# A change to a kernel

A Trainium2 kernel in Tile for eight cores. Each change is traced through the code before it is run; then its result is given, and at the end why.

## The inputs

From the reference program:

~~~python
D_MODEL = 2048
BATCH = 1
SEQ = 512
DEPTH = 1
A_HEADS = 6
A_DK = 128
A_DV = 128
A_CHUNK = 64
B_HEADS = 6
B_DH = 128
B_LATENT = 256
IDX_HEADS = 16
IDX_DIM = 64
TOPK_MAX = 256
Q_BLOCK = 128
C_GROUPS = 4
C_DIM = 128
C_CHUNK = 128
REL_BUCKETS = 32
REL_MAX_DIST = 128
D_FF = 5632
CONV_W = 3
EPS = 1e-6
A_WK = A_HEADS * A_DK
A_WV = A_HEADS * A_DV
B_W = B_HEADS * B_DH
C_W = C_GROUPS * C_DIM
D_MIX = A_WV + B_W + C_W
IN_SIZES = (A_WK, A_WK, A_WV, A_WV, B_W, B_LATENT, IDX_HEADS * IDX_DIM, IDX_DIM, IDX_HEADS, 2 * C_W)
D_IN = A_WK * 2 + A_WV * 2 + B_W + B_LATENT + IDX_HEADS * IDX_DIM + IDX_DIM + IDX_HEADS + 2 * C_W
kernel_name = "hymba_style_hgrn2_dsa_gmlp_trunk"
_first_inputs = setup_float32
_narrow_inputs = setup_float32
~~~

The reference program's inputs, by name, type and shape, before any split over the cores:

~~~text
x: bfloat16 [1, 512, 2048]
norm_mix: bfloat16 [1, 2048]
w_in: bfloat16 [1, 2048, 6224]
lower_bounds: bfloat16 [1, 768]
a_out_gain: bfloat16 [1, 128]
kv_gain: bfloat16 [1, 256]
w_uk: bfloat16 [1, 6, 256, 128]
w_uv: bfloat16 [1, 6, 256, 128]
rel_bias: bfloat16 [32, 6]
gmlp_w: bfloat16 [1, 4, 128, 128]
gmlp_b: bfloat16 [1, 4, 128]
w_out: bfloat16 [1, 2048, 2048]
norm_ffn: bfloat16 [1, 2048]
w_up: bfloat16 [1, 2048, 11264]
conv_w: bfloat16 [1, 3, 11264]
conv_b: bfloat16 [1, 11264]
w_down: bfloat16 [1, 5632, 2048]
norm_final: bfloat16 [2048]
~~~

## The kernel

This version passes the check below. Parts that the changes do not touch are left out, as marked.

~~~python
import math
import ml_dtypes
import numpy as np
import concourse.bass as bass
from concourse import mybir
from concourse.kernels.custom_comms.mesh import (
    tile_mesh_allgather_device,
    tile_mesh_alltoall_device,
)
A = mybir.AluOpType
F = mybir.ActivationFunctionType
BF = mybir.dt.bfloat16
F32 = mybir.dt.float32
FR = mybir.dt.float32r
U16 = mybir.dt.uint16
RG = [list(range(8))]
ALL = ("core_a", "core_b", "hbm")
EPS = 1e-6
NEG = -1e30
def input_shard_spec():
    return {
        "w_out": (None, None, ALL),
        "w_down": (None, ALL, None),
        "norm_ffn": (None, ALL),
        "norm_final": (ALL,),
        "gmlp_w": (None, ("core_a", "core_b"), None, None),
        "gmlp_b": (None, ("core_a", "core_b"), None),
    }
# ... lines 29 to 43 left out
def kernel(tc, ins, outs):
    nc = tc.nc
    V, S, G, PE, SP = nc.vector, nc.scalar, nc.gpsimd, nc.tensor, nc.sync
# ... lines 47 to 68 left out
    NC = consts.shape[1]
# ... lines 70 to 77 left out
    scr = nc.dram_tensor("toep", [7 * 1024], BF)
    NOSYNC = mybir.DependencyInfo(mybir.DependencyClass.NoSync, mybir.DependencyReason.DATA)
    SYNC = mybir.DependencyInfo(mybir.DependencyClass.Sync, mybir.DependencyReason.DATA)
    with tc.sbuf_pool(name="per", bufs=1) as per, tc.psum_pool(name="ps", bufs=1) as psp:
        def mk(pool):
            def f(shape, dt, name, bufs=None, tag=None):
                kw = {}
                if bufs:
                    kw["bufs"] = bufs
                if tag:
                    kw["tag"] = tag
                return pool.tile(shape, dt, name=name, **kw)
            return f
        P = mk(per)
        queue = []
        def ld(out_, in_, depth=3, after=None, order=True):
            i = SP.dma_start(out=out_, in_=in_)
            if order and queue:
                tc.add_manual_dep(i.ins, queue[-1].ins.name, NOSYNC, reason="order")
            if depth and len(queue) >= depth:
                tc.add_manual_dep(i.ins, queue[-depth].ins.name, SYNC, reason="pace")
            if after is not None:
                tc.add_manual_dep(i.ins, after.ins.name, SYNC, reason="pace")
            queue.append(i)
        def mm(name="mm"):
            return psp.tile([128, 512], F32, name=name, tag="mm", bufs=6)
        def trb(shape=(128, 2, 512), dt=BF):
            return psp.tile(list(shape), dt, name="trb", tag="tr", bufs=2)
        def ag(out_, in_, pat, stream):
            tile_mesh_allgather_device(tc, out_, in_, pat, replica_groups=RG, stream=stream)
        cst = P([128, NC], BF, "cst_sb")
        S.dma_start(out=cst[:, 0:128], in_=c_dram[:, 0:128])
# ... lines 110 to 117 left out
        V.memset(half[:], -0.5)
        epsc = P([128, 1], F32, "epsc")
        V.memset(epsc[:], EPS)
        wout = P([128, 16, 256], BF, "wout")
        wupA = P([128, 2, 8, 512], BF, "wupA")
# ... lines 123 to 126 left out
        gfp = P([128, 2], F32, "gfp")
        gfin = P([128, 256], F32, "gfin")
        cw = P([128, 12, 4], F32, "cw")
        with tc.sbuf_pool(name="p1", bufs=1) as p1:
            Q = mk(p1)
            def W4(shape, name, dt=BF):
                return Q(shape, dt, name, tag="w4", bufs=8)
            def T2(name, dt=F32):
                return Q([128, 512], dt, name, tag="t2", bufs=6)
            def T1(name):
                return Q([128, 512], BF, name, tag="t1", bufs=4)
            wz = T1("wz")
            V.memset(wz[:], 0.0)
            wj = T1("wj")
            S.activation(wj[:], wz[:], F.Square)
            wm = mm("wm")
            for i in range(9):
# ... lines 144 to 153 left out
            def ldx(c):
                ld(xs[c][:], xr[:, :, c * 512:(c + 1) * 512], 0)
# ... lines 156 to 164 left out
            def ldA(j, after=None):
                off = pid * 128 + c6 * pid * 256 + c6 * 768 + (768 * j - c6 * (640 * j))
                off = off.with_bounds(min_val=0, max_val=3840)
                wA[j] = W4([128, 16, 128], f"wA{j}")
                for q in range(2):
                    ld(wA[j][:, 8 * q:8 * q + 8], win[:, 8 * q:8 * q + 8, bass.ds(off, 128)], after=after if q == 0 else None)
# ... lines 171 to 184 left out
            iqr = Q([128, 8, 64], FR, "iqr")
            order = tc.manual_schedule(engines={mybir.EngineType.PE})
            order.__enter__()
            xg = {}
            tps = {}
            def tpose(c, kk):
                tps[c, kk] = trb()
                for k2 in range(2):
                    for t in range(4):
                        PE.transpose(tps[c, kk][:, k2, t * 128:t * 128 + 128],
                                     xs[c][:, t, (kk * 2 + k2) * 128:(kk * 2 + k2 + 1) * 128], idb)
            def tevac(c, kk):
                tp = tps[c, kk]
                if kk == 0:
                    xg[c] = Q([128, 4, 512], FR, f"xg{c}", tag="w8", bufs=2)
                for k2 in range(2):
                    kl = kk * 2 + k2
                    k = c * 4 + kl
                    if kk == 0:
                        S.activation(xg[c][:, kl, :], tp[:, k2, :], F.Copy, scale=gk[:, k:k + 1])
                    else:
                        V.tensor_scalar(xg[c][:, kl, :], tp[:, k2, :], gk[:, k:k + 1], None, op0=A.mult)
            def tposes(c, kk):
                tpose(c, kk)
                tevac(c, kk)
            def iqmm(c, kk):
                for kl in (kk * 2, kk * 2 + 1):
                    k = c * 4 + kl
                    PE.matmul(iq_ps[:], lhsT=widr[:, k, 0:128], rhs=xg[c][:, kl, :], start=k == 0, stop=k == 15)
# ... lines 214 to 223 left out
            def xcopies(c):
                V.tensor_copy(xm[:, c * 4:c * 4 + 4, :], xg[c][:, :, bass.ds(pid * 64, 64)])
                if c < 3:
                    i = G.tensor_copy(xT[c][:, 0:2, :], xg[c][:, 0:2, :])
                    tc.add_manual_dep(i.ins, wcast.ins.name, NOSYNC, reason="order")
                    S.copy(xT[c][:, 2, :], xg[c][:, 2, :])
                    V.tensor_copy(xT[c][:, 3, :], xg[c][:, 3, :])
            def ikmm(c):
                for k in range(c * 4, c * 4 + 4):
                    PE.matmul(ik_ps[0:64, 0:80], lhsT=xm[:, k, :], rhs=widr[:, k, 128:208], start=k == 0, stop=k == 15)
# ... lines 234 to 246 left out
            for i in range(4):
                S.activation(T1("jk4")[0:64, :], xmy[:, i * 512:i * 512 + 512], F.Square, accum_out=ss4[0:64, i:i + 1])
            rstd = Q([128, 1], F32, "rstd")
            V.tensor_reduce(rstd[0:64, :], ss4[0:64, :], mybir.AxisListType.X, A.add)
            V.tensor_copy(rstd[64:128, :], rstd[0:64, :])
            V.tensor_scalar(rstd[:], rstd[:], 1.0 / 2048, EPS, op0=A.mult, op1=A.add)
            ipow = G.tensor_tensor(rstd[:], rstd[:], half[:, 0:1], A.pow)
            dg = Q([64, 64], F32, "dg")
# ... lines 255 to 280 left out
            ld(wckv[:, 0:8], win[:, 0:8, 3840:4096], 0)
            bias = Q([128, 3, 512], BF, "bias")
            vis = Q([128, 512], BF, "vis")
            for h in range(2):
# ... lines 285 to 298 left out
            ikT = Q([128, 8, 64], FR, "ikT")
            ag(ikT[:], ag1s[:], "R p f -> S p R f", "a")
            rss = Q([128, 64], F32, "rss")
            gate = V.tensor_copy(rss[:], tp2[:])
            rsb = Q([128, 512], F32, "rsb")
            ag(rsb[:].rearrange("p (a b) -> p a b", a=8), rss[:], "R p f -> S p R f", "c")
            V.tensor_copy(xT[3][:, 0:2, :], xg[3][:, 0:2, :])
            S.copy(xT[3][:, 2:4, :], xg[3][:, 2:4, :])
# ... lines 307 to 313 left out
            tc.add_manual_dep(i.ins, ipow.ins.name, NOSYNC, reason="order")
            def proj_mm(j, t=None, k0=0, k1=16):
                t = t or mm("pj")
                for k in range(k0, k1):
                    PE.matmul(t[:], lhsT=wA[j][:, k, :], rhs=xT[k // 4][:, k % 4, :], start=k == 0, stop=k == 15)
                return t
            def proj_evac(t, dst):
                raw = T2("raw")
                S.copy(raw[:], t[:])
                return G.tensor_tensor(dst, raw[:], rsb[:], A.mult)
            def proj(j, dst):
                proj_evac(proj_mm(j), dst)
# ... lines 326 to 331 left out
            tc.no_sync_barrier()
            order2 = tc.manual_schedule(engines={mybir.EngineType.DVE})
            order2.__enter__()
            V.tensor_copy(bd[0:64, :, 0:64], iqr[0:64])
# ... lines 336 to 338 left out
            def relmm(r):
                rps[r] = mm("rp")
                PE.matmul(rps[r][:], lhsT=bd[:, r, :], rhs=ikT[:], start=True, stop=True)
            for r in range(3):
                relmm(r)
            for r in range(8):
# ... lines 345 to 351 left out
                if r + 3 < 8:
                    relmm(r + 3)
                PE.matmul(sc_ps[:], lhsT=W2[:, r, :], rhs=rl[:], start=r == 0, stop=False)
            PE.matmul(sc_ps[:], lhsT=idb, rhs=vis[:], start=False, stop=True)
            wk = Q([128, 256], F32, "wk")
            V.tensor_copy(wk[0:64, :], sc_ps[0:64, 0:256])
# ... lines 358 to 371 left out
            V.tensor_tensor(oth[:], oth[:], srt[:], A.min)
            V.tensor_reduce(thr[:], oth[:], mybir.AxisListType.X, A.max)
            madd = Q([128, 512], BF, "madd")
            last = V.tensor_scalar(madd[:], sc[:], thr[:], NEG, op0=A.is_lt, op1=A.mult)
# ... lines 376 to 381 left out
            for h in range(2):
                off = (pid * -64 + (448 + 1024 * h)).with_bounds(min_val=1024 * h, max_val=1024 * h + 448)
                ld(bias[h * 64:h * 64 + 64, :, :], bass.AP(scr, off, [[1, 64], [2048, 3], [1, 512]]), 0)
            def sld(out, in_):
                tc.add_manual_dep(SP.dma_start(out=out, in_=in_).ins, queue[-1].ins.name, NOSYNC, reason="order")
# ... lines 387 to 397 left out
            ldA(3)
            mskc = Q([128, 6, 32], U16, "mskc")
            sld(out=mskc[:], in_=m_dram[:, :].rearrange("p (a b) -> p a b", a=6))
            gw = Q([128, 128], BF, "gw")
# ... lines 402 to 405 left out
            sld(out=gb[:], in_=ins["gmlp_b"][0])
            G.dma_start(out=gfin[:], in_=ins["norm_final"][:].partition_broadcast(128))
            bqb = Q([128, 16, 208], BF, "bqb", tag="wx")[:].rearrange("p a b -> p (a b)")
            bqs = bqb[:, 0:1536].rearrange("p (j n) -> p j n", j=3)
# ... lines 410 to 419 left out
            S.activation(ab[:], fF, F.Abs)
            S.activation(ab[:], ab[:], F.Exp, scale=-1.0)
            lf = T2("lf")
            G.tensor_scalar(lf[:], fF, -1.0, 0.0, op0=A.mult, op1=A.max)
            S.activation(ab[:], ab[:], F.Ln, bias=1.0)
            lfr = Q([128, 512], FR, "lfr", tag="t2", bufs=6)
            G.tensor_tensor(lfr[:], lf[:], ab[:], A.add)
            q_ps = proj_mm(0)
            ckf = Q([64, 256], F32, "ckf")
            S.activation(ckf[:], ck_ps[0:64, 0:256], F.Copy, scale=rstd[0:64, :])
            css = Q([64, 1], F32, "css")
            S.activation(T1("cj")[0:64, 0:256], ckf[:], F.Square, accum_out=css[:])
            G.tensor_tensor(ckf[:], ckf[:], kvg[0:64, :], A.mult)
            G.tensor_scalar(css[:], css[:], 1.0 / 256, EPS, op0=A.mult, op1=A.add)
            G.tensor_tensor(css[:], css[:], half[0:64, 0:1], A.pow)
            cks = Q([128, 384], BF, "cks")
            S.activation(cks[0:64, 0:256], ckf[:], F.Copy, scale=css[:])
            S.activation(cks[64:128, 0:256], ckf[:], F.Copy, scale=css[:])
            S.copy(bqs[:, 1, :], fF)
            kt = T2("kt")
            S.activation(kt[:], fF, F.Tanh, scale=-0.5)
            kk_ = Q([128, 512], BF, "kk_")
            G.tensor_scalar(kk_[:], kt[:], 0.5, 0.5, op0=A.mult, op1=A.add)
            proj_evac(q_ps, bqs[:, 0, :])
            i_ps = proj_mm(2, None, 0, 12)
# ... lines 445 to 448 left out
            ckr = Q([128, 8, 384], BF, "ckr")
            ag(ckr[:], cks[:], "R p f -> S p R f", "a")
            ctok = Q([128, 4, 256], BF, "ctok")
            cT = ckr[:, :, 256:384]
# ... lines 453 to 460 left out
            th = T2("th")
            S.activation(th[:], fQ, F.Tanh, scale=0.5)
            proj_mm(2, i_ps, 12, 16)
            iev = proj_evac(i_ps, bqs[:, 2, :])
# ... lines 465 to 467 left out
            tc.add_manual_dep(i.ins, iev.ins.name, NOSYNC, reason="order")
            G.tensor_tensor(sq[:], th[:], fQ, A.add)
            ld(wuv, wuv_d, after=iev)
            ld(xcol[:], xr[:, :, bass.ds(pid * 256, 256)])
# ... lines 472 to 481 left out
            for gu in range(2):
                src = ins["conv_w"][0, :, bass.ds(pid * 704 + 5632 * gu, 704)]
                sld(out=cwr[gu * 4:gu * 4 + 3, :], in_=src)
                sld(out=cwr[gu * 4 + 3:gu * 4 + 4, :], in_=ins["conv_b"][:, bass.ds(pid * 704 + 5632 * gu, 704)])
            def expo(terms):
                ps = mm("ex")
                jobs = [(c, cc_, m) for c in range(4) for cc_, m in terms(c)]
                for n, (c, src_c, m) in enumerate(jobs):
                    PE.matmul(ps[:, c * 128:c * 128 + 128], lhsT=lfT[:, src_c, :], rhs=m,
                              start=n == 0, stop=n == len(jobs) - 1, skip_group_check=True)
                e = T1("lve")
                S.activation(e[:], ps[:], F.Exp, scale=-1.0)
                return e
            def prod(e, h, g1, g2):
                T = Q([128, 512], BF, "lvT", bufs=3)
                v = lambda t: t[:].rearrange("p (b two h) -> p b two h", two=2, h=h)
                ev, Tv = v(e), v(T)
                i1 = g1.tensor_tensor(Tv[:, :, 0, :], ev[:, :, 0, :], v(kk_)[:, :, 0, :], A.mult)
                i2 = g2.tensor_tensor(Tv[:, :, 1, :], ev[:, :, 1, :], v(sq)[:, :, 1, :], A.mult)
                if g2 is V:
                    tc.add_manual_dep(i1.ins, last.ins.name, NOSYNC, reason="order")
                    tc.add_manual_dep(i2.ins, last.ins.name, NOSYNC, reason="order")
                return T
# ... lines 505 to 509 left out
            D = [None]
            def s256(T):
                ps = mm("lv")
                for s in range(2):
                    PE.matmul(ps[:, s * 256:s * 256 + 256], lhsT=T[:, s * 128:s * 128 + 128], rhs=T[:, 256:512], start=True, stop=True)
                S.copy(at3[:].rearrange("p a b -> p (a b)"), ps[:])
            def s128(T):
                ps = mm("lv")
                for s in range(2):
                    PE.matmul(ps[:, s * 128:s * 128 + 128], lhsT=T[:, s * 256:s * 256 + 128], rhs=T[:, s * 256 + 128:s * 256 + 256], start=True, stop=True)
                S.copy(at2[:].rearrange("p a b -> p (a b)"), ps[:, 0:256])
            def sblk(h):
                def f(T):
                    if h == 64:
                        D[0] = mm("D")
                        PE.matmul(D[0][:], lhsT=zerb, rhs=T[:], start=True, stop=False, skip_group_check=True)
                    for c in range(4):
                        for b in range(0, 128, 2 * h):
                            o = c * 128 + b
                            PE.matmul(D[0][b:b + h, o + h:o + 2 * h], lhsT=T[:, o:o + h], rhs=T[:, o + h:o + 2 * h],
                                      start=False, stop=True, skip_group_check=True)
                    if h == 32:
                        S.copy(at[:].rearrange("p a b -> p (a b)"), D[0][:])
                return f
            def ssub(n, a_, b_):
                ps = mm("lv")
                for c in range(4):
                    for j in range(4):
                        o = c * 128 + j * 32
                        PE.matmul(ps[32 * j:32 * j + 32, c * 32:c * 32 + 32], lhsT=a_[:, o:o + 32], rhs=b_[:, o:o + 32],
                                  start=True, stop=True, skip_group_check=True)
                V.copy_predicated(atc[:], mskc[:, n, :].unsqueeze(1).to_broadcast([128, 4, 32]),
                                  ps[:, 0:128].rearrange("p (a b) -> p a b", a=4))
# ... lines 543 to 551 left out
            def ex(i):
                es[i] = expo(steps[i][0])
            def pr(k, g1=None, g2=None):
                Ts[k] = prod(es[k], steps[k][1], g1 or V, g2 or V)
            def st(k):
                steps[k][2](Ts[k])
# ... lines 558 to 560 left out
            def cunit(j):
                t = mm("cj")
                for k in range(16):
                    PE.matmul(t[:, 0:256], lhsT=wc[j][:, k, :], rhs=xT[k // 4][:, k % 4, bass.ds(hsel * 256, 256)], start=k == 0, stop=k == 15)
                w_ = T2(f"cu{j}")
                f, f2 = w_[:, 0:256], w_[:, 256:512]
                i = V.tensor_tensor(f, t[:, 0:256], rsb[:, bass.ds(hsel * 256, 256)], A.mult)
                tc.add_manual_dep(i.ins, last.ins.name, NOSYNC, reason="order")
                gef[j] = (f, f2)
            def cact(j):
                f, f2 = gef[j]
                i = S.activation(f2, f, F.Square, scale=math.sqrt(0.044715))
                tc.add_manual_dep(i.ins, iql.ins.name, NOSYNC, reason="order")
                i = V.scalar_tensor_tensor(f2, f2, 1.0, f, op0=A.add, op1=A.mult)
                tc.add_manual_dep(i.ins, nmi[1 - j].ins.name, NOSYNC, reason="order")
                S.activation(f2, f2, F.Tanh, scale=math.sqrt(2.0 / math.pi))
                V.scalar_tensor_tensor(f2, f2, 1.0, f, op0=A.add, op1=A.mult)
                ge[j] = f2
            pes = {}
            nmi = []
            def logits(p):
                t = mm("lg")
                for c in range(2):
                    PE.matmul(t[:], lhsT=ql[:, c, 2 * p:2 * p + 2, :].rearrange("p a b -> p (a b)"),
                              rhs=cT[:, :, c * 64:c * 64 + 64], start=c == 0, stop=False)
                PE.matmul(t[:], lhsT=flip, rhs=bias[:, p, :], start=False, stop=True)
                nm = Q([128, 1], F32, "nm", bufs=2)
                nmi.append(V.tensor_reduce(nm[:], t[:], mybir.AxisListType.X, A.max, negate=True))
                pe = Q([128, 512], BF, "pe", bufs=3)
                sm = Q([128, 1], F32, "sm", bufs=2)
                S.activation(pe[:], t[:], F.Exp, bias=nm[:], accum_out=sm[:])
                V.reciprocal(sm[:], sm[:])
                V.tensor_scalar(pe[:], pe[:], sm[:], None, op0=A.mult)
                pes[p] = pe
            def ptr(p):
                tp = trb((128, 4, 128), BF)
                for st_ in range(4):
                    PE.transpose(tp[:, st_, :], pes[p][:, st_ * 128:st_ * 128 + 128], idb)
                (V.tensor_copy if p % 2 else S.copy)(pT[:, :, p * 128:p * 128 + 128], tp[:])
# ... lines 600 to 602 left out
            def gpart(n):
                g_ps[0] = proj_mm(3, g_ps[0], 4 * n, 4 * n + 4)
                if n == 3:
                    V.tensor_tensor(fG, g_ps[0][:], rsb[:], A.mult)
                    S.activation(th2[:], fG, F.Tanh, scale=0.5)
            th2 = T2("th2")
            ex(0)
# ... lines 610 to 612 left out
            for p in range(3):
                (G if p else V).tensor_tensor(bias[:, p, :], bias[:, p, :], madd[:], A.add)
            for h in range(0, 6, 3):
                tp = trb((128, 3, 2, 128), BF)
# ... lines 617 to 634 left out
            for c in range(2):
                t = mm("ql")
                for h in range(6):
                    PE.matmul(t[:, h * 64:h * 64 + 64], lhsT=ukT[:, h, c, :], rhs=bqr[:, h % 3, 6 + h // 3, :], start=True, stop=True)
                iql = S.activation(ql[:, c].rearrange("p a b -> p (a b)"), t[:, 0:384], F.Copy, scale=128.0 ** -0.5)
            ex(3)
            st(0)
# ... lines 642 to 664 left out
            rv = Q([128, 2], F32, "rv")
            V.tensor_scalar(rv[:], mv[:, :, 1], 4 * EPS, None, op0=A.add)
            G.tensor_tensor(rv[:], rv[:], half[:, 0:2], A.pow)
            cunit(0)
            for n in range(2):
                V.tensor_scalar(vn[:, n, :], tp[:, n, :], mv[:, n, 0:1], rv[:, n:n + 1], op0=A.subtract, op1=A.mult)
            pr(5)
            ex(6)
# ... lines 673 to 686 left out
            for n in range(2):
                PE.matmul(mx[:, n * 128:n * 128 + 128], lhsT=vn[:, n, :], rhs=gwT[:], start=n == 0, stop=False, skip_group_check=True)
                PE.matmul(mx[:, n * 128:n * 128 + 128], lhsT=onesb[0:1, :], rhs=gb[:], start=False, stop=n == 1, skip_group_check=True)
            oC = Q([128, 256], BF, "oC")
            V.scalar_tensor_tensor(oC[:], mx[:, 0:256], 0.5, ge[0], op0=A.mult, op1=A.mult)
            ag(mixC[:], oC[:], "R p f -> S p R f", "d")
            st(6)
            st(7)
# ... lines 695 to 706 left out
            for j in range(2):
                for tt in range(4):
                    PE.matmul(xps[j][:, tt * 128:tt * 128 + 128], lhsT=xcol[:, tt, j * 128:j * 128 + 128], rhs=idb, start=tt == 0, stop=False, skip_group_check=True)
            o_ps = mm("o_ps")
            first = True
            for t in range(4):
                PE.matmul(o_ps[:, t * 128:t * 128 + 128], lhsT=itok[:, t, :], rhs=at[:, t, :], start=first, stop=False, skip_group_check=True)
                first = False
            for s in range(2):
                PE.matmul(o_ps[:, s * 256 + 128:s * 256 + 256], lhsT=itok[:, 2 * s, :], rhs=at2[:, s, :], start=False, stop=False, skip_group_check=True)
            for s in range(2):
                PE.matmul(o_ps[:, 256:512], lhsT=itok[:, s, :], rhs=at3[:, s, :], start=False, stop=s == 1, skip_group_check=True)
            i = V.scalar_tensor_tensor(sg[:], th2[:], 1.0, fG, op0=A.add, op1=A.mult)
            tc.add_manual_dep(i.ins, iat.ins.name, NOSYNC, reason="order")
            t = mm("ob")
            for h in range(6):
                for c in range(2):
                    PE.matmul(t[:, h * 64:h * 64 + 64], lhsT=wuv[:, h, c, :], rhs=ol[:, c, h * 64:h * 64 + 64], start=c == 0, stop=c == 1)
            oB = Q([128, 384], BF, "oB")
            V.tensor_copy(oB[:], t[:, 0:384])
            ag(mixB[:], oB[:].rearrange("p (a b) -> p a b", a=6), "R p a f -> S p R a f", "a")
            osq = T1("osq")
            on = mm("on")
            r4 = Q([128, 4], F32, "r4")
            r4r = Q([128, 4], FR, "r4r")
            aogf = Q([128, 1], F32, "aogf")
            G.tensor_scalar(aogf[:], aog[:], 0.25 * 128 ** 0.5, None, op0=A.mult)
            og = T2("og")
            orr = mm("orr")
            oA = [T1(f"oA{h}")[:, 0:256] for h in range(2)]
            for h in range(2):
                S.activation(osq[:, h * 256:h * 256 + 256], o_ps[:, h * 256:h * 256 + 256], F.Square, scale=0.5)
            for h in range(2):
                for c in (2 * h, 2 * h + 1):
                    PE.matmul(on[:, c:c + 1], lhsT=osq[:, c * 128:c * 128 + 128], rhs=onesb[:, 0:1], start=c == 0, stop=c == 3, skip_group_check=True)
                c2 = slice(2 * h, 2 * h + 2)
                ir4 = V.tensor_scalar(r4[:, c2], on[:, c2], 128 * EPS, None, op0=A.add)
                G.tensor_tensor(r4r[:, c2], r4[:, c2], half[:, c2], A.pow)
            def xB(h, j):
                for k in range(6):
                    PE.matmul(xps[j][:, h * 256:h * 256 + 256], lhsT=wout[:, 6 + k, j * 128:j * 128 + 128], rhs=mixB[:, 4 * h:4 * h + 4, k, :],
                              start=False, stop=False, skip_group_check=True)
            def xC(h, j):
                for g in range(4):
                    PE.matmul(xps[j][:, h * 256:h * 256 + 256], lhsT=wout[:, 12 + g, j * 128:j * 128 + 128], rhs=mixC[:, 2 * g + h, :],
                              start=False, stop=False, skip_group_check=True)
            xC(0, 0)
            xC(0, 1)
            for h in range(2):
                hs = slice(h * 256, h * 256 + 256)
                iog = V.scalar_tensor_tensor(og[:, hs], o_ps[:, hs], aogf[:], sg[:, hs], op0=A.mult, op1=A.mult)
                tc.add_manual_dep(iog.ins, ir4.ins.name, NOSYNC, reason="order")
                for c in (2 * h, 2 * h + 1):
                    PE.matmul(orr[:, c * 128:c * 128 + 128], lhsT=r4r[:, c:c + 1].to_broadcast([128, 128]), rhs=idr, start=c == 0, stop=c == 3, skip_group_check=True)
                V.tensor_tensor(oA[h], og[:, hs], orr[:, hs], A.mult)
                ag(mixA[h][:], oA[h], "R p f -> S p R f", "cd"[h])
            xC(1, 0)
            xC(1, 1)
            tp = trb((128, 2), BF)
            PE.transpose(tp[:], gfr[:], idb[0:2, 0:2])
            V.tensor_copy(gfp[:], tp[:])
            tpc = trb((128, 6, 8), BF)
            for i in range(6):
                n = 128 if i < 5 else 64
                PE.transpose(tpc[0:n, i, :], cwr[:, i * 128:i * 128 + n], idb[0:8, 0:8])
            for i in range(5):
                V.tensor_copy(cw[:, 2 * i:2 * i + 2, :], tpc[:, i, :].rearrange("p (a b) -> p a b", a=2))
            V.tensor_copy(cw[0:64, 10, :], tpc[0:64, 5, 0:4])
            V.tensor_copy(cw[64:128, 10, :], tpc[0:64, 5, 4:8])
        with tc.sbuf_pool(name="p2", bufs=1, reuse_waits="tile") as p2:
            R = mk(p2)
            h2 = [R([128, 2, 8, 256], BF, f"h2_{j}") for j in range(2)]
            x2 = R([128, 2, 512], F32, "x2")
            x2h = R([128, 2, 512], BF, "x2h")
            x2l = R([128, 2, 512], BF, "x2l")
            h2s = [[R([128, 256], BF, f"h2s{j}{h}") for h in range(2)] for j in range(2)]
            sq2 = R([128, 2, 512], BF, "sq2")
            for h in range(2):
                hs = slice(h * 256, h * 256 + 256)
                for j in range(2):
                    xB(h, j)
                for j in range(2):
                    for k in range(6):
                        PE.matmul(xps[j][:, hs], lhsT=wout[:, k, j * 128:j * 128 + 128], rhs=mixA[h][:, k, :], start=False, stop=k == 5 and h == 1, skip_group_check=True)
                    V.tensor_scalar(h2s[j][h][:], xps[j][:, hs], gfp[:, j:j + 1], None, op0=A.mult)
                    ag(h2[j][:, h], h2s[j][h][:], "R p f -> S p R f", "abcd"[2 * h + j])
            for j in range(2):
                S.activation(sq2[:, j], xps[j][:], F.Square)
                S.copy(x2[:, j], xps[j][:])
            act = [R([128, 512], BF, f"act{i}") for i in range(6)]
            aT = [R([128, 514], BF, f"aT{i}") for i in range(4)]
            for a in aT:
                G.memset(a[:, 0:2], 0.0)
            na = [0]
            wupB = R([128, 2, 8, 896], BF, "wupB")
            wdn = R([128, 6, 2048], BF, "wdn")
            def load_rest(m):
                for dst, n, off in ((0, 448, 256), (512, 384, 5888), (448, 64, 6272)):
                    for j in range(2):
                        ld(wupB[:, j, :, dst:dst + n], wupr[j, :, :, bass.ds(pid * 704 + off, n)], after=m)
                for k in range(6):
                    n = 128 if k < 5 else 64
                    ld(wdn[0:n, k, :], ins["w_down"][0, k * 128:k * 128 + n, :])
                ld(wdn[64:128, 5, :], ins["w_down"][0, 640:704, :])
            def up_pass(lhs, ci):
                t = pre.pop(ci, None)
                if t is None:
                    t = mm("up")
                    for j in range(2):
                        for r in range(8):
                            PE.matmul(t[:], lhsT=lhs(j, r), rhs=h2[j][:, :, r, :], start=j == 0 and r == 0, stop=j == 1 and r == 7)
                a = aT[na[0] % 4]
                na[0] += 1
                V.tensor_tensor(a[:, 2:514], t[:], rs2[:], A.mult)
                y = R([128, 512], F32, "y", bufs=4)
                S.activation(y[:], a[:, 2:514], F.Identity, scale=cw[:, ci, 2:3], bias=cw[:, ci, 3:4])
                V.scalar_tensor_tensor(y[:], a[:, 1:513], cw[:, ci, 1:2], y[:], op0=A.mult, op1=A.add)
                V.scalar_tensor_tensor(y[:], a[:, 0:512], cw[:, ci, 0:1], y[:], op0=A.mult, op1=A.add)
                return y
            def wcol(i, gu):
                if i < 2:
                    o = gu * 256 + i * 128
                    return lambda j, r: wupA[:, j, r, o:o + 128]
                o = gu * 512 + (i - 2) * 128
                return lambda j, r: wupB[:, j, r, o:o + 128]
            np_ = 4
            cols = [(0, 0), (0, 1), (1, 0), (1, 1)]
            pre = {i: mm("up") for i in range(np_)}
            def piece(j, h):
                for i in range(np_):
                    lhs = wcol(*cols[i])
                    for r in range(8):
                        m = PE.matmul(pre[i][:, h * 256:h * 256 + 256], lhsT=lhs(j, r), rhs=h2[j][:, h, r, :],
                                      start=j == 0 and h == 0 and r == 0, stop=j == 1 and h == 1 and r == 7, skip_group_check=True)
                    if i == 0 and j == 0 and h == 0:
                        load_rest(m)
            piece(0, 0)
            st_ps = mm("st")
            for j in range(2):
                PE.matmul(st_ps[0:16, :], lhsT=selb, rhs=sq2[:, j], start=j == 0, stop=j == 1)
            sts = R([16, 512], BF, "sts")
            V.tensor_copy(sts[:], st_ps[0:16, :])
            str_ = R([128, 512], BF, "str_")
            ag(str_[:], sts[:], "R p f -> S (R p) f", "a")
            piece(1, 0)
            piece(0, 1)
            t = mm("st2")
            PE.matmul(t[:], lhsT=onesb, rhs=str_[:], start=True, stop=True)
            rs2 = R([128, 512], F32, "rs2")
            S.activation(rs2[:], t[:], F.Ln, scale=1.0 / 2048, bias=epsc[:])
            S.activation(rs2[:], rs2[:], F.Exp, scale=-0.5)
            piece(1, 1)
            order.__exit__(None, None, None)
            V.tensor_copy(x2h[:], x2[:])
            V.tensor_tensor(x2l[:], x2[:], x2h[:], A.subtract)
            for i in range(5):
                yg = up_pass(wcol(i, 0), 2 * i)
                sl = R([128, 512], F32, "sl", bufs=2)
                S.activation(sl[:], yg[:], F.Silu)
                yu = up_pass(wcol(i, 1), 2 * i + 1)
                V.tensor_tensor(act[i][:], sl[:], yu[:], A.mult)
            ym = up_pass(lambda j, r: wupB[:, j, r, 384:512], 10)
            sl = R([128, 512], F32, "sl", bufs=2)
            S.activation(sl[0:64, :], ym[0:64, :], F.Silu)
            yu = R([64, 512], F32, "yu")
            V.tensor_copy(yu[:], ym[64:128, :])
            V.tensor_tensor(act[5][0:64, :], sl[0:64, :], yu[:], A.mult)
            V.tensor_copy(act[5][64:128, :], act[5][0:64, :])
            rcvs = {}
            snds, rcvs2, frs, dns = {}, {}, {}, {}
            wd4 = wdn[:].rearrange("p k (s h f) -> p k s h f", h=2, f=128)
            def rhs(t, n, k):
                if t == 3:
                    return wd4[:, k, 4 * (n % 2):4 * (n % 2) + 4, n // 2, :]
                return wdn[:, k, n * 512:n * 512 + 512]
            def down5(t, n):
                dns[t, n] = mm("dn")
                for k in range(5):
                    PE.matmul(dns[t, n][:], lhsT=act[k][:, t * 128:t * 128 + 128], rhs=rhs(t, n, k), start=k == 0, stop=False)
            def down(t, m):
                ts = slice(t * 128, t * 128 + 128)
                for i in range(2):
                    if (t, 2 * m + i) not in dns:
                        down5(t, 2 * m + i)
                for i in range(2):
                    ps = slice(64 * i, 64 * i + 64)
                    PE.matmul(dns[t, 2 * m + i][:], lhsT=act[5][ps, ts], rhs=rhs(t, 2 * m + i, 5)[ps], start=False, stop=True)
                if t == 3:
                    snds[m] = R([128, 8, 128], BF, f"sndh{m}", tag="snd", bufs=2)
                    dst = [snds[m][:, 4 * i:4 * i + 4, :] for i in range(2)]
                else:
                    if m == 0:
                        snds[t] = R([128, 8, 256], BF, "snd", bufs=2)
                    dst = [snds[t][:, 4 * m + 2 * i:4 * m + 2 * i + 2, :] for i in range(2)]
                for i in range(2):
                    (S.copy if i or (t, m) == (2, 1) else V.tensor_copy)(dst[i].rearrange("p a b -> p (a b)"), dns[t, 2 * m + i][:])
                if t < 3 and m == 1:
                    rcvs[t] = R([128, 8, 256], BF, "rcv", bufs=4)
                    tile_mesh_alltoall_device(tc, rcvs[t][:], snds[t][:], "R p S f -> S p R f", replica_groups=RG, stream="ab"[t % 2])
                if t == 3:
                    if m == 0:
                        rcvs[3] = R([128, 2, 8, 128], BF, "rcv3", tag="rcv", bufs=4)
                    tile_mesh_alltoall_device(tc, rcvs[3][:, m], snds[m][:], "R p S f -> S p R f", replica_groups=RG, stream="ba"[m])
            def residual(y, t, j, last):
                ts = slice(t * 128, t * 128 + 128)
                js = slice(j * 128, j * 128 + 128)
                PE.matmul(y[:, js], lhsT=x2h[:, j, ts], rhs=idb, start=j == 0, stop=False, skip_group_check=True)
                PE.matmul(y[:, js], lhsT=x2l[:, j, ts], rhs=idb, start=False, stop=last, skip_group_check=True)
            def total(t):
                rcv = rcvs[t]
                y = mm("yf")
                for j in range(2):
                    residual(y, t, j, j == 1 and t < 2)
                fs = R([128, 258], BF, "fs", bufs=2)
                sst = R([128, 1], F32, "sst", bufs=2)
                if t == 2:
                    for r in range(8):
                        PE.matmul(y[:, 0:256], lhsT=idb, rhs=rcv[:, r, :], start=False, stop=r == 7, skip_group_check=True)
                    ys = y[:, 0:256]
                else:
                    ys = R([128, 512], F32, "ysum", tag="y", bufs=4)[:, 0:256]
                    V.tensor_reduce(ys, rcv[:].rearrange("p r f -> p f r"), mybir.AxisListType.X, A.add)
                    V.tensor_tensor(ys, ys, y[:, 0:256], A.add)
                jk = R([128, 256], F32, "jk")
                S.activation(jk[:], ys, F.Square, accum_out=sst[:])
                V.tensor_tensor(fs[:, 0:256], ys, gfin[:], A.mult)
                V.tensor_copy(fs[:, 256:257], sst[:])
                V.tensor_tensor(fs[:, 257:258], sst[:], fs[:, 256:257], A.subtract)
                frs[t] = R([128, 8, 258], BF, "fr", bufs=4)
                ag(frs[t][:], fs[:], "R p f -> S p R f", "cd"[t % 2])
            sst3 = [R([128, 1], F32, f"sst3{h}") for h in range(2)]
            fr3 = R([128, 2064], BF, "fr3", tag="fr", bufs=4)
            fr3 = [fr3[:, 0:1024].rearrange("p (r f) -> p r f", r=8), fr3[:, 1024:2064].rearrange("p (r f) -> p r f", r=8)]
            def half_total(h):
                y = mm("yh")
                ts = slice(384, 512)
                PE.matmul(y[:, 0:128], lhsT=x2h[:, h, ts], rhs=idb, start=True, stop=False, skip_group_check=True)
                PE.matmul(y[:, 0:128], lhsT=x2l[:, h, ts], rhs=idb, start=False, stop=False, skip_group_check=True)
                for r in range(8):
                    PE.matmul(y[:, 0:128], lhsT=idb, rhs=rcvs[3][:, h, r, :], start=False, stop=r == 7, skip_group_check=True)
                fs = R([128, 258], BF, "fsh", tag="y", bufs=4)
                jk = R([128, 256], F32, "jk")
                S.activation(jk[:, 0:128], y[:, 0:128], F.Square, accum_out=sst3[h][:])
                ifs = V.tensor_tensor(fs[:, 0:128], y[:, 0:128], gfin[:, h * 128:h * 128 + 128], A.mult)
                if h == 1:
                    V.tensor_tensor(sst3[1][:], sst3[1][:], sst3[0][:], A.add)
                    V.tensor_copy(fs[:, 128:129], sst3[1][:])
                    ifs = V.tensor_tensor(fs[:, 129:130], sst3[1][:], fs[:, 128:129], A.subtract)
                ag(fr3[h], fs[:, 0:128 + 2 * h], "R p f -> S p R f", "dc"[h])
                return ifs
            def scale(src):
                tot = R([128, 1], F32, "tot", bufs=2)
                V.tensor_reduce(tot[:], src, mybir.AxisListType.XY, A.add)
                S.activation(tot[:], tot[:], F.Sqrt, scale=1.0 / 2048, bias=epsc[:])
                V.reciprocal(tot[:], tot[:])
                return tot
            def final(t, store=True):
                ts = slice(t * 128, t * 128 + 128)
                ob = R([128, 8, 256], BF, "ob", **(dict(tag="rcv", bufs=4) if t == 3 else dict(bufs=2)))
                if t < 3:
                    tot = scale(frs[t][:, :, 256:258])
                    V.tensor_scalar(ob[:], frs[t][:, :, 0:256], tot[:], None, op0=A.mult)
                    if store:
                        SP.dma_start(out=out[0, ts, :], in_=ob[:].rearrange("p a b -> p (a b)"))
                    return ob
                else:
                    tot = scale(fr3[1][:, :, 128:130])
                    for g in range(2):
                        gs = slice(4 * g, 4 * g + 4)
                        for h in range(2):
                            if g == 0:
                                V.tensor_scalar(ob[:, gs, h * 128:h * 128 + 128], fr3[h][:, gs, 0:128], tot[:], None, op0=A.mult)
                            else:
                                S.activation(ob[:, gs, h * 128:h * 128 + 128], fr3[h][:, gs, 0:128], F.Copy, scale=tot[:])
                        SP.dma_start(out=out[0, ts, g * 1024:g * 1024 + 1024], in_=ob[:, gs].rearrange("p a b -> p (a b)"))
            with tc.manual_schedule(engines={mybir.EngineType.PE, mybir.EngineType.DVE, mybir.EngineType.Activation}):
                for n in range(4):
                    down5(0, n)
                down(0, 0)
                down(0, 1)
                down(1, 0)
                total(0)
                sqd = R([128, 1], F32, "sqd")
                S.activation(sqd[:], epsc[:], F.Sqrt)
                down(1, 1)
                down(2, 0)
                down(2, 1)
                final(0)
                total(1)
                down(3, 0)
                down(3, 1)
                ob1 = final(1, False)
                total(2)
                half_total(0)
                ifs = half_total(1)
                i = SP.dma_start(out=out[0, 128:256, :], in_=ob1[:].rearrange("p a b -> p (a b)"))
                tc.add_manual_dep(i.ins, ifs.ins.name, SYNC, reason="order")
                final(2)
                final(3)
~~~

## The check

Each version is built for the chip and then run in the instruction-level simulator with its race detector on. The run must end, and the outputs must be finite and agree with the reference within bounds. A version can fail by a data race, a semaphore race, a deadlock, NaN or inf, wrong values, a read of memory that it has not written, or a refusal by the build. The simulator fills memory that was never written with NaN and refuses most reads of bytes that still belong to an earlier tile. Tile gives a tile its slot at its first write; tiles of one tag take their slots in the order in which the code first writes them, while other ready work may be reordered; a deadlock over slots is found when the kernel is built.

## Change 1, to the kernel above

~~~diff
--- before.py
+++ after.py
@@ -918,7 +918,6 @@
                 for j in range(2):
                     residual(y, t, j, j == 1 and t < 2)
                 fs = R([128, 258], BF, "fs", bufs=2)
-                sst = R([128, 1], F32, "sst", bufs=2)
                 if t == 2:
                     for r in range(8):
                         PE.matmul(y[:, 0:256], lhsT=idb, rhs=rcv[:, r, :], start=False, stop=r == 7, skip_group_check=True)
@@ -928,15 +927,14 @@
                     V.tensor_reduce(ys, rcv[:].rearrange("p r f -> p f r"), mybir.AxisListType.X, A.add)
                     V.tensor_tensor(ys, ys, y[:, 0:256], A.add)
                 jk = R([128, 256], F32, "jk")
-                S.activation(jk[:], ys, F.Square, accum_out=sst[:])
+                S.activation(jk[:], ys, F.Square, accum_out=fs[:, 256:258].bitcast(F32))
                 V.tensor_tensor(fs[:, 0:256], ys, gfin[:], A.mult)
-                V.tensor_copy(fs[:, 256:257], sst[:])
-                V.tensor_tensor(fs[:, 257:258], sst[:], fs[:, 256:257], A.subtract)
                 frs[t] = R([128, 8, 258], BF, "fr", bufs=4)
                 ag(frs[t][:], fs[:], "R p f -> S p R f", "cd"[t % 2])
-            sst3 = [R([128, 1], F32, f"sst3{h}") for h in range(2)]
-            fr3 = R([128, 2064], BF, "fr3", tag="fr", bufs=4)
-            fr3 = [fr3[:, 0:1024].rearrange("p (r f) -> p r f", r=8), fr3[:, 1024:2064].rearrange("p (r f) -> p r f", r=8)]
+            fr3 = R([128, 2080], BF, "fr3", tag="fr", bufs=4)
+            fr3 = [fr3[:, h * 1040:h * 1040 + 1040].rearrange("p (r f) -> p r f", r=8) for h in range(2)]
+            sq2d = R([128, 2], F32, "sq2d")
+            sqd, tota = sq2d[:, 0:1], sq2d[:, 1:2]
             def half_total(h):
                 y = mm("yh")
                 ts = slice(384, 512)
@@ -946,31 +944,29 @@
                     PE.matmul(y[:, 0:128], lhsT=idb, rhs=rcvs[3][:, h, r, :], start=False, stop=r == 7, skip_group_check=True)
                 fs = R([128, 258], BF, "fsh", tag="y", bufs=4)
                 jk = R([128, 256], F32, "jk")
-                S.activation(jk[:, 0:128], y[:, 0:128], F.Square, accum_out=sst3[h][:])
-                ifs = V.tensor_tensor(fs[:, 0:128], y[:, 0:128], gfin[:, h * 128:h * 128 + 128], A.mult)
-                if h == 1:
-                    V.tensor_tensor(sst3[1][:], sst3[1][:], sst3[0][:], A.add)
-                    V.tensor_copy(fs[:, 128:129], sst3[1][:])
-                    ifs = V.tensor_tensor(fs[:, 129:130], sst3[1][:], fs[:, 128:129], A.subtract)
-                ag(fr3[h], fs[:, 0:128 + 2 * h], "R p f -> S p R f", "dc"[h])
+                ifs = S.activation(jk[:, 0:128], y[:, 0:128], F.Square, accum_out=fs[:, 128:130].bitcast(F32))
+                V.tensor_tensor(fs[:, 0:128], y[:, 0:128], gfin[:, h * 128:h * 128 + 128], A.mult)
+                ag(fr3[h], fs[:, 0:130], "R p f -> S p R f", "db"[h])
                 return ifs
-            def scale(src):
+            def scale(src, bias):
                 tot = R([128, 1], F32, "tot", bufs=2)
-                V.tensor_reduce(tot[:], src, mybir.AxisListType.XY, A.add)
-                S.activation(tot[:], tot[:], F.Sqrt, scale=1.0 / 2048, bias=epsc[:])
+                V.tensor_reduce(tot[:], src.bitcast(F32), mybir.AxisListType.XY, A.add)
+                S.activation(tot[:], tot[:], F.Sqrt, scale=1.0 / 2048, bias=bias)
                 V.reciprocal(tot[:], tot[:])
                 return tot
             def final(t, store=True):
                 ts = slice(t * 128, t * 128 + 128)
                 ob = R([128, 8, 256], BF, "ob", **(dict(tag="rcv", bufs=4) if t == 3 else dict(bufs=2)))
                 if t < 3:
-                    tot = scale(frs[t][:, :, 256:258])
+                    tot = scale(frs[t][:, :, 256:258], epsc[:])
                     V.tensor_scalar(ob[:], frs[t][:, :, 0:256], tot[:], None, op0=A.mult)
                     if store:
                         SP.dma_start(out=out[0, ts, :], in_=ob[:].rearrange("p a b -> p (a b)"))
                     return ob
                 else:
-                    tot = scale(fr3[1][:, :, 128:130])
+                    V.tensor_reduce(tota, fr3[0][:, :, 128:130].bitcast(F32), mybir.AxisListType.XY, A.add)
+                    V.tensor_scalar(tota, tota, 1.0 / 2048, EPS, op0=A.mult, op1=A.add)
+                    tot = scale(fr3[1][:, :, 128:130], tota)
                     for g in range(2):
                         gs = slice(4 * g, 4 * g + 4)
                         for h in range(2):
@@ -986,18 +982,17 @@
                 down(0, 1)
                 down(1, 0)
                 total(0)
-                sqd = R([128, 1], F32, "sqd")
-                S.activation(sqd[:], epsc[:], F.Sqrt)
+                S.activation(sqd, epsc[:], F.Sqrt)
                 down(1, 1)
                 down(2, 0)
+                final(0)
                 down(2, 1)
-                final(0)
                 total(1)
                 down(3, 0)
                 down(3, 1)
-                ob1 = final(1, False)
                 total(2)
                 half_total(0)
+                ob1 = final(1, False)
                 ifs = half_total(1)
                 i = SP.dma_start(out=out[0, 128:256, :], in_=ob1[:].rearrange("p a b -> p (a b)"))
                 tc.add_manual_dep(i.ins, ifs.ins.name, SYNC, reason="order")
~~~

### Trace

1. The diff, hunk by hunk.
   - `total`: tile `sst` goes. The ACT accumulator now lands in `fs[:, 256:258].bitcast(F32)`, and the high/low split on DVE goes.
   - `sst3` goes. `fr3` grows from 2064 to 2080 bf16 as two views of 8 rows by 130. `sq2d` [128,2] F32 is new, with views `sqd` and `tota`.
   - `half_total`: the accumulator goes to `fs[:, 128:130].bitcast(F32)` for both h. `ifs` is now the ACT instruction, both gathers send 130 columns, and the streams change from "dc" to "db".
   - `scale`: takes a `bias` and reduces a bitcast source.
   - `final`: t=3 reduces half 0 into `tota` and passes it as bias.
   - Schedule: `sqd` uses the new view, `final(0)` moves before `down(2, 1)`, and `final(1, False)` moves between the two halves.

2. Is the bitcast aligned? In `fs`, column 256 is byte 512 and column 128 is byte 256, both multiples of 4. A row of `frs[t]` is 516 bytes, so the fp32 step is 129 and the offset 128. A row of `fr3` is 260 bytes (step 65, offset 64), and the second half starts at byte 2080. All divide by 4, as the Trainium skill's SBUF page requires of an operand start. The view [128,8,2] bf16 becomes [128,8,1] F32.

3. Does every core's sum travel whole? The gather is a same-dtype bf16 copy, so both 16-bit halves arrive beside each other. For t<3, r=0 reads columns 256:258 of row 0, r=4 those of row 4, r=7 those of row 7. These eight fp32 words are the eight squared sums. Formerly high plus low over sixteen bf16 gave the same total more roughly.

4. Can raw fp32 halves show up as NaN on the way? The low half viewed as bf16 has all-ones exponent bits in about one value of 256, and there are 5·128 sums per core, so such patterns will occur. Which instruction does arithmetic on them as bf16? `V.tensor_scalar(ob[:], frs[t][:, :, 0:256]...)` stops at 256, and the t=3 reads use `fr3[h][:, gs, 0:128]`. Only the bitcast reduces touch the tail. The gather only moves bits. Arithmetic is clean. Whether the check looks at bf16 values in a plain copy is not shown, and that remains a residual risk.

5. Are all bytes of `fs` written before the gather? In `total`, ACT writes 256:258 and DVE writes 0:256, and `fs[:]` is 258 wide. In `half_total`, ACT writes 128:130, DVE writes 0:128, and 0:130 is sent for both halves. Both writers touch the tile that the gather reads, so Tile adds waits on both. The ACT instruction writes fp32 sums through an fp32 view, so no low-precision accumulator arises.

6. Is the t=3 normalisation right? Half 0: `tota` = sum0/2048 + EPS on DVE, in place after its reduce with Tile's dependency between them. Then `scale` reduces half 1 and ACT computes sqrt(sum1/2048 + tota). The total is (sum0+sum1)/2048 + EPS, taken once each. Removing the addition of `sst3[0]` to `sst3[1]` is matched by sending half 0's sum separately. For t<3 the bias is still `epsc[:]`. The bias is a [128,1] F32 pointer operand in SBUF, which ACTIVATE accepts.

7. Does `sq2d` mix its columns? `S.activation(sqd, epsc[:], F.Sqrt)` writes column 0 and nobody reads it. `tota` is column 1, written by the DVE reduce before any read. No unwritten byte is read.

8. Space: a `fr` slot goes from 4128 to 4160 bytes per partition, times four is 128 bytes more. Gone are two `sst`, two `sst3` and `sqd`, five 32-byte units; one `sq2d` unit is added. Net: 128 + 32 − 160 = 0 bytes.

9. Slots. Tag `fr` (4): `frs[0]`, `frs[1]`, `frs[2]`, `fr3`, no reuse. Tag `y` (4): the last users are ysum 0, ysum 1, fsh 0 and fsh 1, behind earlier `y` tiles that the up passes already consumed. `ob` (2): ob0, ob1, then ob2 waits for the store of ob0, which was issued at `final(0)`. `tot` (2): the third waits for the first, already used by its `tensor_scalar`. `rcv`: the t=3 `ob` waits for `rcvs[0]`, read in `total(0)`.

10. Can the moved `final(0)` block anything for ever? DVE and ACT now wait there for the gather of `frs[0]` on "c". Its senders need only `total(0)`, which stands earlier on every core. `down(2, 1)` follows on PE, and its PSUM tiles need slots six tiles back: going backwards from (2,2), (2,1) and (2,0) are `down(2,0)`'s, then (1,3), (1,2), the y of `total(0)`, then (1,1). All of these have their evacuations earlier in DVE and ACT order. No cycle closes.

11. `final(1, False)` after `half_total(0)`: it waits for the "d" gather of `total(1)`, sent before. `half_total(0)` waits for the alltoall of `down(3, 0)` on "b", issued earlier. PE can run into `half_total(1)` without DVE: its `yh` tile needs a slot six back, namely one from `down(3, 0)`, whose copies come earlier. No loop.

12. Streams. The gather of `fr3[1]` moves from "c" to "b". In the printed lines "b" earlier carried the h2 gather with h=0, j=1, the alltoall of t=1 and that of t=3, m=0. Its last alltoall feeds `half_total(0)`, which precedes the new gather in program order on every core. Mixing gather and alltoall on one stream already occurs on "a". All cores issue the same sequence per stream. The helper's internals are not printed.

13. The manual dependency: the store of `ob1` now waits on the ACT Square of half 1. It is a pacing edge; the data edge from `ob1`'s `tensor_scalar` remains Tile's. The Square does not depend on that store, so no cycle appears.

14. PSUM: in `half_total`, `y` is read by ACT Square and then DVE, both on one tile, which Tile serialises by bank. In `total` the order is unchanged.

15. Weighing: no printed line yields a fault. The riskiest new access is the fp32 accumulator written into a bf16 tile and read back after the gather; it is closed by 4-byte alignment and by every bf16 reader stopping at column 256 or 128. The remaining doubt is a finite check on copied halves. The forecast is a pass.

Verdict before the run: it passes the check (chance of passing: 75 in 100).

### Result

The version produced NaN or inf.

~~~text
concourse.bass_interp.WorkerFailure: Worker process crashed during simulation: 3 (exit code 1), 4 (exit code 1), 5 (exit code 1), 8 (exit code 1)
Worker 3 raised bass_rust.NonfiniteError: fs_1787 has 1 nan elements, 0.0030281007751937986%
(The other workers' errors are in this exception's `raised`, and on stderr.)
~~~

## Trying a fix

Steps 4 and 15 left this open. 1 of 128·258 = 33024 elements is 0.003028%: worker 3's whole `fs`, which `ag` reads as bf16, holds an fp32 low half with NaN bits. Gathers need fp32 elements, whose exponent comes from the high half; `fsh` has the same slip.

~~~diff
--- before.py
+++ after.py
@@ -918,5 +918,5 @@
                 for j in range(2):
                     residual(y, t, j, j == 1 and t < 2)
-                fs = R([128, 258], BF, "fs", bufs=2)
+                fs = R([128, 129], F32, "fs", bufs=2)
                 if t == 2:
                     for r in range(8):
@@ -928,10 +928,10 @@
                     V.tensor_tensor(ys, ys, y[:, 0:256], A.add)
                 jk = R([128, 256], F32, "jk")
-                S.activation(jk[:], ys, F.Square, accum_out=fs[:, 256:258].bitcast(F32))
-                V.tensor_tensor(fs[:, 0:256], ys, gfin[:], A.mult)
-                frs[t] = R([128, 8, 258], BF, "fr", bufs=4)
+                S.activation(jk[:], ys, F.Square, accum_out=fs[:, 128:129])
+                V.tensor_tensor(fs[:, 0:128].bitcast(BF), ys, gfin[:], A.mult)
+                frs[t] = R([128, 8, 129], F32, "fr", bufs=4)
                 ag(frs[t][:], fs[:], "R p f -> S p R f", "cd"[t % 2])
-            fr3 = R([128, 2080], BF, "fr3", tag="fr", bufs=4)
-            fr3 = [fr3[:, h * 1040:h * 1040 + 1040].rearrange("p (r f) -> p r f", r=8) for h in range(2)]
+            fr3 = R([128, 1040], F32, "fr3", tag="fr", bufs=4)
+            fr3 = [fr3[:, h * 520:h * 520 + 520].rearrange("p (r f) -> p r f", r=8) for h in range(2)]
             sq2d = R([128, 2], F32, "sq2d")
             sqd, tota = sq2d[:, 0:1], sq2d[:, 1:2]
@@ -943,13 +943,13 @@
                 for r in range(8):
                     PE.matmul(y[:, 0:128], lhsT=idb, rhs=rcvs[3][:, h, r, :], start=False, stop=r == 7, skip_group_check=True)
-                fs = R([128, 258], BF, "fsh", tag="y", bufs=4)
+                fs = R([128, 65], F32, "fsh", tag="y", bufs=4)
                 jk = R([128, 256], F32, "jk")
-                ifs = S.activation(jk[:, 0:128], y[:, 0:128], F.Square, accum_out=fs[:, 128:130].bitcast(F32))
-                V.tensor_tensor(fs[:, 0:128], y[:, 0:128], gfin[:, h * 128:h * 128 + 128], A.mult)
-                ag(fr3[h], fs[:, 0:130], "R p f -> S p R f", "db"[h])
+                ifs = S.activation(jk[:, 0:128], y[:, 0:128], F.Square, accum_out=fs[:, 64:65])
+                V.tensor_tensor(fs[:, 0:64].bitcast(BF), y[:, 0:128], gfin[:, h * 128:h * 128 + 128], A.mult)
+                ag(fr3[h], fs[:], "R p f -> S p R f", "db"[h])
                 return ifs
             def scale(src, bias):
                 tot = R([128, 1], F32, "tot", bufs=2)
-                V.tensor_reduce(tot[:], src.bitcast(F32), mybir.AxisListType.XY, A.add)
+                V.tensor_reduce(tot[:], src, mybir.AxisListType.XY, A.add)
                 S.activation(tot[:], tot[:], F.Sqrt, scale=1.0 / 2048, bias=bias)
                 V.reciprocal(tot[:], tot[:])
@@ -959,20 +959,20 @@
                 ob = R([128, 8, 256], BF, "ob", **(dict(tag="rcv", bufs=4) if t == 3 else dict(bufs=2)))
                 if t < 3:
-                    tot = scale(frs[t][:, :, 256:258], epsc[:])
-                    V.tensor_scalar(ob[:], frs[t][:, :, 0:256], tot[:], None, op0=A.mult)
+                    tot = scale(frs[t][:, :, 128:129], epsc[:])
+                    V.tensor_scalar(ob[:], frs[t][:, :, 0:128].bitcast(BF), tot[:], None, op0=A.mult)
                     if store:
                         SP.dma_start(out=out[0, ts, :], in_=ob[:].rearrange("p a b -> p (a b)"))
                     return ob
                 else:
-                    V.tensor_reduce(tota, fr3[0][:, :, 128:130].bitcast(F32), mybir.AxisListType.XY, A.add)
+                    V.tensor_reduce(tota, fr3[0][:, :, 64:65], mybir.AxisListType.XY, A.add)
                     V.tensor_scalar(tota, tota, 1.0 / 2048, EPS, op0=A.mult, op1=A.add)
-                    tot = scale(fr3[1][:, :, 128:130], tota)
+                    tot = scale(fr3[1][:, :, 64:65], tota)
                     for g in range(2):
                         gs = slice(4 * g, 4 * g + 4)
                         for h in range(2):
                             if g == 0:
-                                V.tensor_scalar(ob[:, gs, h * 128:h * 128 + 128], fr3[h][:, gs, 0:128], tot[:], None, op0=A.mult)
+                                V.tensor_scalar(ob[:, gs, h * 128:h * 128 + 128], fr3[h][:, gs, 0:64].bitcast(BF), tot[:], None, op0=A.mult)
                             else:
-                                S.activation(ob[:, gs, h * 128:h * 128 + 128], fr3[h][:, gs, 0:128], F.Copy, scale=tot[:])
+                                S.activation(ob[:, gs, h * 128:h * 128 + 128], fr3[h][:, gs, 0:64].bitcast(BF), F.Copy, scale=tot[:])
                         SP.dma_start(out=out[0, ts, g * 1024:g * 1024 + 1024], in_=ob[:, gs].rearrange("p a b -> p (a b)"))
             with tc.manual_schedule(engines={mybir.EngineType.PE, mybir.EngineType.DVE, mybir.EngineType.Activation}):
~~~

Every gathered element is now fp32: a true sum, or two finite bf16 values whose high one supplies a finite exponent. No bf16 view covers a sum. Byte widths and slots stay as they were. The new risk is the widening `bitcast(BF)` on sliced views, which no printed line used before; the reordered tail and the gather on stream "b" also remain unproved. A pass is more likely than not. Chance of passing: 83 in 100.

The patched version passed the check.

The pass confirms that the sums travel unharmed as fp32 elements; no hunk was tested alone, and the patched version was not run on a chip. The patch quiets the check: the gathers move the same bits as before. It gives up nothing of the change. "Gathers need fp32 elements" is too narrow, since 16-bit integers also carry the bits. "Byte widths" did not all stay: `fsh` shrank from 516 to 260 bytes, within its slot.

## Why change 1 failed

The deciding rule comes from the check, which fails NaN by the dtype under which bytes are seen. Before the change, `V.tensor_copy(fs[:, 256:257], sst[:])` and the subtract after it converted the sum into two finite bf16 values. That a plain copy triggers the refusal is inferred from the element count and the code.

Only the simulator's check objects. On a chip the gather has equal dtypes at both ends, and the Trainium skill's DMA page lists casting only where they differ or the destination is float32r, so the bits arrive unchanged and are read as fp32.

The trace in hindsight. Step 4 reached the cause and let it go. It stated that "such patterns will occur", then wrote "Arithmetic is clean" and left copies as "a residual risk". The forecast of a pass then rested on the finite check not reaching plain copies, which no printed line supports.

Its sentence "Only the bitcast reduces touch the tail" holds for arithmetic alone, since `ag(frs[t][:], fs[:], ...)` reads all 258 columns as bf16. Step 15 widened it into a false claim, "every bf16 reader stopping at column 256 or 128", which the gathers of `fs[:]` and `fs[:, 0:130]` disprove.

The trace's own rate gives about 2.5 all-ones halves per core over its five tiles. With that count, a finite check that reaches these copies was nearly sure to fire on some core. The alignment that step 2 counts holds.

To carry over. When a change packs raw fp32 words into a bf16 tile through a bitcast, check every access that still sees those bytes as bf16, plain gathers included, because this simulator refuses NaN patterns there. Carrying the bytes in an fp32 tile avoids it where the other elements are pairs of finite bf16 values: the high value of each pair gives the word a finite exponent.
